# A change to a kernel

A Trainium2 kernel in raw Bass. Each change is traced through the code before it is run; then its result is given, and at the end why.

## The inputs

From the reference program:

~~~python
D_MODEL = 1024
BATCH = 1
SEQ = 256
DEPTH = 2
N_MEM = 256
A_HEADS = 4
A_QK_DIM = 64
A_V_DIM = 2 * A_QK_DIM
A_QK_COLS = A_HEADS * 2 * A_QK_DIM
A_WIDTH = A_HEADS * A_V_DIM
POOL_WINDOWS = (2, 4, 8, 16)
POOL_GROUPS = len(POOL_WINDOWS)
POOL_GROUP_DIM = (D_MODEL // 2) // POOL_GROUPS
POOL_WIDTH = POOL_GROUPS * POOL_GROUP_DIM
EVEN_IN = 2 * A_QK_COLS + A_WIDTH + POOL_WIDTH
EVEN_MIX = A_WIDTH + POOL_WIDTH
CONV_WIDTH = 3
CONV_DIM = D_MODEL
X_HEADS = 4
X_HEAD_DIM = D_MODEL // X_HEADS
D_FF = 4 * D_MODEL
REL_BUCKETS = 32
REL_MAX_EXACT = REL_BUCKETS // 2
REL_MAX_DIST = 128
Q_BLOCK = 128
N_EVEN = (DEPTH + 1) // 2
N_ODD = DEPTH // 2
EPS = 1e-6
DEPTH_2 = 1
FOX_HEADS = 8
FOX_HEAD_DIM = 64
FOX_WIDTH = FOX_HEADS * FOX_HEAD_DIM
RET_HEADS = 4
RET_HEAD_DIM = 128
RET_WIDTH = RET_HEADS * RET_HEAD_DIM
MIX_WIDTH = FOX_WIDTH + RET_WIDTH
D_FF_2 = 4 * D_MODEL
RET_CHUNK = 128
ROPE_BASE = 10000.0
N_MOD = 6
IN_COLS = 4 * FOX_WIDTH + FOX_HEADS + 4 * RET_WIDTH
def setup_inputs(seed=0):
    out = dict(first_inputs(seed))
    for name, value in second_inputs(seed + 1).items():
        if name != "x":
            out[name + "_2"] = value
    return out
def setup_inputs(seed=0):
    import zlib
    import numpy as np
    out = dict(_drawn_inputs(seed))
    spreads = {}
    factors = {'mem_norm_g': 8.0,
     'norm_xattn_g': 8.0,
     'final_norm_g': 2.728,
     'lambda_q1': 8.0,
     'subln_g': 4.621,
     'q_norm_gain_2': 8.0,
     'k_norm_gain_2': 8.0,
     'fox_out_gain_2': 30.102,
     'ret_out_gain_2': 27.244}
    for name, (base, spread) in spreads.items():
        noise = np.random.default_rng([zlib.crc32(name.encode()), seed]).standard_normal(out[name].shape)
        drawn = base * np.exp(spread * noise) if base else spread * noise
        out[name] = __import__('jax').numpy.asarray(drawn.astype(out[name].dtype))
    for name, factor in factors.items():
        out[name] = (out[name] * factor).astype(out[name].dtype)
    return out
~~~

## The kernel

This version passes the check below. Parts that the changes do not touch are left out, as marked.

~~~python
from contextlib import ExitStack
import math
import numpy as np
import concourse.bass as bass
from concourse import mybir
F32 = mybir.dt.float32
F32R = mybir.dt.float32r
BF16 = mybir.dt.bfloat16
ALU = mybir.AluOpType
ACT = mybir.ActivationFunctionType
AX_X = mybir.AxisListType.X
P = 128
D = 1024
S = 256
T = S // P
KC = D // P
NB = 512
HC = KC // 2
HALF = HC * NB
RING = 4
# ... lines 21 to 64 left out
UNIT = {}
# ... lines 66 to 68 left out
    UNIT[_name] = len(UNITS)
# ... lines 70 to 75 left out
ORDER = []
# ... lines 77 to 84 left out
POS = {half: p for p, half in enumerate(ORDER)}
# ... lines 86 to 90 left out
class Signal:
    def __init__(self, sem, labels):
        self.sem = sem
# ... lines 94 to 96 left out
    def at(self, label):
        return self.sem, self.value[label]
    def up(self, label):
        assert self.order[self.raised] == label, (self.order[self.raised], label)
        self.raised += 1
        return self.sem, 1
def constants():
# ... lines 104 to 126 left out
    decay = np.where(diff[:, None, :] >= 0,
# ... lines 128 to 141 left out
def program(nc, ctx, d, out):
    def sb(name, shape, dt=F32):
        return ctx.enter_context(nc.sbuf_tensor(name, shape, dt))
    def sem(name):
        return ctx.enter_context(nc.semaphore(name))
    def signal(name, labels):
        return Signal(sem(name), labels)
    raw = sb("raw", [P, RING, HC, NB])
    hi = sb("hi", [P, RING, HC, NB], F32R)
    lo = sb("lo", [P, RING, HC, NB], F32R)
    xt = sb("xt", [P, KC, 2, S], F32R)
    xt_hi, xt_lo = xt[:, :, 0, :], xt[:, :, 1, :]
    yt_hi = sb("yt_hi", [P, KC, S], F32R)
    yt_lo = sb("yt_lo", [P, KC, S], F32R)
    with nc.sbuf_tensor("mt", [P, KC, 2, S], F32R) as mt:
        mt_hi, mt_lo = mt[:, :, 0, :], mt[:, :, 1, :]
    late = sb("late", [P, 4096])
# ... lines 159 to 162 left out
    ident = sb("ident", [P, P])
# ... lines 164 to 175 left out
    lam = sb("lam", [P, 8])
# ... lines 177 to 181 left out
    gain_col, q_scale = sb("gain_col", [P, KC]), sb("q_scale", [P, T])
    ps = ctx.enter_context(nc.psum_tensor("ps", [P, 8, NB], F32))
# ... lines 184 to 191 left out
    def cut(ap, a):
        return ap.rearrange("p (a b) -> p a b", a=a)
# ... lines 194 to 199 left out
    kv_k, kv_v = w(5120, KC, S), w(7168, T, D)
# ... lines 201 to 203 left out
    gain, gain_rows = w(9216, D), w(9216, P)[0:KC]
    pool_t, a_t = w(10240, 4, S), w(10240, 2, 4, P)
    bucket_m, rel, bias_row = w(10368, 384), w(10752, 4), w(10756, 384)
    diff_o, diff_sq = w(0, 4, S), w(1024, 4, S)
    cq_t, p_t = w(0, KC, S), w(2048, 2, 4, P)
# ... lines 209 to 217 left out
    k_aug, q_aug = late[:, 0:1040], late[:, 1040:2080]
    k_aug = k_aug.rearrange("p (t a b) -> p t a b", t=T, a=8)
    q_aug = q_aug.rearrange("p (t a b) -> p t a b", t=T, a=8)
    head_sq = late[:, 2080:3104].rearrange("p (a b) -> p a b", a=2)
# ... lines 222 to 224 left out
    lf_z, lf_a = late[:, 3104:3360], late[:, 3360:3616]
    lf_nat, cum_junk = late[:, 3616:3632], late[:, 3632:3648]
    mean_sq, tot_sq = late[:, 3648:3712], late[:, 3712:3728]
    head_r, ff_raw = late[:, 3728:3792], late[:, 3792:3856]
    mod_t = (w(3200, P)[0:24], late[0:24, 3856:3984])
    e0, e1a, e1b = cut(hn[:, 0, :], 8), cut(hn[:, 1, :], 4), late[:, 0:1024].rearrange("p (a b) -> p a b", a=4)
    e_t0, e_t1 = w(8192, 8, P), late[:, 1040:3088].rearrange("p (a b) -> p a b", a=16)
    fo_nat, ro_nat = w(9216, T, NB), w(8192, T, NB)
    rq_nat, rk_nat = w(6144, T, NB), w(0, T, NB)
    rq_t, rk_t, rv_nat = w(5120, 4, S), w(6144, 4, S), w(7168, T, NB)
    ret_p, decay_m = w(2048, 4, S + P), w(1024, 4, S)
    gate_m_row, scale_f_row, shift_f_row, gate_f_row = w(0, D), w(10240, D), w(4096, D), w(7168, D)
    gated = w(5120, 2 * T, NB)
    mod_dram = nc.dram_tensor("mod_rows", (48, P), F32, kind="Internal").ap()
    def mod_row(n):
        return bass.AP(tensor=mod_dram.tensor, offset=n * D, ap=[[0, P], [1, D]])
# ... lines 241 to 253 stand in the diff
    bias_stored, out_stored = sem("bias_stored"), sem("out_stored")
    stat_tiles = [(n, t) for n in STATS for t in range(T)]
    norm_tiles = [(n, t) for n in NORMS for t in range(T)]
    EARLY = [("mix0", t) for t in range(T)] + [("mem", t) for t in range(T)]
    SQ_ORDER = []
    for _n in STATS:
        if _n not in ("final", "mix2"):
            SQ_ORDER += [(_n, t, b) for t in range(T) for b in range(2)]
    ROOT_ORDER = [(n, t) for n, t, b in SQ_ORDER if b == 1]
    squares = signal("squares_summed", SQ_ORDER)
    mean_done = signal("mean_done", [x for x in ROOT_ORDER if x[0] != "mlp2"])
# ... lines 265 to 271 stand in the diff
    set_up = sem("constants_set")
    bias_masked = signal("bias_masked", [0, 1])
    pool_y_ready = signal("pool_y_ready", [0, 1])
    YT = [("pool", 0), ("pool", 1), ("diff", 0), ("diff", 1), ("conv", 0), ("conv", 1)]
    yt_ready = signal("yt_ready", YT)
    yt_hi_ready = signal("yt_hi_ready", YT[0:4] + [("x0", hd) for hd in range(4)] + YT[4:6]
                         + [("x1", hd) for hd in range(4)]
# ... lines 279 to 281 left out
    GROUPS = [(name, g) for name in ("d", "x0", "x1") for g in range(4)]
# ... lines 283 to 305 left out
    mod_turned, mod_stored = signal("mod_turned", [0, 1]), sem("mod_stored")
# ... lines 307 to 334 left out
    fill_count = [0] * 8
    def fill(label):
        return fills[label][1]
    def read(label):
        n, _, k = fills[label]
        return freed[n], k
    def free(label):
# ... lines 342 to 349 stand in the diff
    for _u in range(NU):
        name = NAME[_u]
        if (name in ("q0", "q1")
                or (name == "conv" and (_u - UNIT["conv"]) % 3 == 0)
                or (name in ("mlp0", "mlp1", "mlp2") and (_u - UNIT[name]) % 4 < 2
                    and (int(name[3]), (_u - UNIT[name]) // 4, (_u - UNIT[name]) % 4) not in BY_TILE)):
            MERGED.append(_u)
# ... lines 357 to 361 left out
    def _(pe):
        XT, YT_, MT = (xt_hi, xt_lo, xt), (yt_hi, yt_lo), (mt_hi, mt_lo, mt)
        def claim(n, label):
            if claims[n]:
                pe.wait_ge(freed[n], claims[n])
            claims[n] += 1
            fills[label] = (n, None, claims[n])
            return ps[:, n, :]
        def filled_by(mm, label):
            n, _, k = fills[label]
            fill_count[n] += 1
            fills[label] = (n, (filled[n], fill_count[n]), k)
            mm.then_inc(filled[n], 1)
        def used(mm, u, b, label=None):
            p = POS[(u, b)]
            mm.then_inc(half_used, 1)
            if label is not None:
                n, _, k = fills[label]
                fills[label] = (n, (half_used, p + 1), k)
        def need(u, b):
            pe.wait_ge(lo_ready, split_count(POS[(u, b)]))
# ... lines 383 to 385 left out
        def unit_w(u, x, banks, waits=((), ()), hooks={}):
            for b in range(2):
                slot = POS[(u, b)] % RING
                for j in range(4):
# ... lines 390 to 394 left out
                    if b == 0 and j % 2 == 0:
                        claim(banks[j // 2], ("u", u, j // 2))
                    o = ps[:, banks[j // 2], (j % 2) * S:(j % 2 + 1) * S]
                    for k in range(HC):
                        c = b * HC + k
                        for n, (xs, ws) in enumerate(((x[0], hi), (x[0], lo), (x[1], hi))):
                            mm = pe.matmul(o, ws[:, slot, k, j * P:(j + 1) * P], xs[:, c, :],
                                           start=(c == 0 and n == 0 and j % 2 == 0),
                                           stop=(c == KC - 1 and n == 2), skip_group_check=True)
                    if b == 1 and j == 1:
                        filled_by(mm, ("u", u, 0))
                used(mm, u, b, ("u", u, 1) if b else None)
# ... lines 407 to 428 left out
        def tile_half(u, b, x, t, n, first, last, hooks={}, key=None, lower=None):
            slot = POS[(u, b)] % RING
            for k in range(HC):
                if key + (k,) in hooks:
                    hooks[key + (k,)]()
                c = b * HC + k
                for i, (xs, ws) in enumerate(((x[0], hi), (x[0], lo), (x[1], hi))):
                    if lower is not None and k == 0 and i == 2:
                        pe.wait_ge(*lower)
                    mm = pe.matmul(ps[:, n, :], xs[:, c, t * P:(t + 1) * P], ws[:, slot, k, :],
                                   start=(first and k == 0 and i == 0), stop=(last and k == HC - 1 and i == 2),
                                   skip_group_check=True)
            return mm
# ... lines 442 to 483 left out
        def transposes(n, t):
            pe.wait_ge(*normed.at((n, t)))
            for j in range(2):
                o = claim(turn_bank(t, j), (n, t, j))
                for k in range(HC):
                    c = j * HC + k
                    mm = pe.transpose(o[:, k * P:(k + 1) * P], hn[:, t, c * P:(c + 1) * P], ident[:, :])
                filled_by(mm, (n, t, j))
        def transposes_by_half(n, t):
            for j in range(2):
                pe.wait_ge(*rows_ready.at((n, t, j)))
                o = claim(turn_bank(t, j), (n, t, j))
                for k in range(HC):
                    c = j * HC + k
                    mm = pe.transpose(o[:, k * P:(k + 1) * P], hn[:, t, c * P:(c + 1) * P], ident[:, :])
                filled_by(mm, (n, t, j))
# ... lines 500 to 507 left out
        def turn_probs(grp, e, heads, tiles, part=0, n=6):
            o = claim(n, ("t", grp, part))
            for i, (a, b) in enumerate([(a, b) for a in heads for b in tiles]):
                mm = pe.transpose(o[:, i * P:(i + 1) * P], e[:, a, b * P:(b + 1) * P], ident[:, :])
            filled_by(mm, ("t", grp, part))
        def head_sums(name, halves, sq):
            pe.wait_ge(set_up, 4)
            pe.wait_ge(*hsq.at(name))
            o = claim(4, ("h", name))
            n = halves.shape[1]
            for t in range(T):
                for c in range(4):
                    mm = pe.matmul(o[:, (4 * t + c) * n:(4 * t + c + 1) * n],
                                   sq[:, c, t * P:(t + 1) * P], halves, start=True, stop=True,
                                   skip_group_check=True)
            filled_by(mm, ("h", name))
        def head_back(name, wide=None):
            pe.wait_ge(*hinverse.at(name))
            for b in range(2):
                o = claim(4 + b, ("b", name, b))
                for c in (2 * b, 2 * b + 1):
                    for t in range(T):
# ... lines 530 to 532 left out
                        mm = pe.matmul(o[:, (c % 2) * S + t * P:(c % 2) * S + (t + 1) * P],
                                       r, ident[:, :], start=True, stop=True, skip_group_check=True)
                filled_by(mm, ("b", name, b))
        def mod_turn(n, b):
            def run():
                pe.wait_ge(*mod_ready.at(n))
                o = claim(b, ("mod", n))
                filled_by(pe.transpose(o[0:24, 0:P], mod[:, 24 * n:24 * n + 24], ident[:, :]), ("mod", n))
# ... lines 541 to 561 stand in the diff
                pe.wait_ge(*rstd_done.at(("mix0", t)))
                c = stat_tiles.index(("mix0", t))
# ... lines 564 to 592 stand in the diff
        evicted(UNIT["l0_u"])
        for g in range(4):
            n = g // 2
            if g % 2 == 0:
                claim(4 + n, ("pool_t", n))
            for t in range(T):
                mm = pe.matmul(ps[:, 4 + n, (g % 2) * S + t * P:(g % 2 + 1) * S], u_nat[:, t, g * P:(g + 1) * P],
                               pool_m[:, t, g, t * P:], start=(t == 0), stop=(t == T - 1), skip_group_check=True)
            if g % 2 == 1:
                filled_by(mm, ("pool_t", n))
        def pooled():
            for g in range(4):
                n = g // 2
                if g % 2 == 0:
                    pe.wait_ge(*read(("pool_t", n)))
                    claim(6 + n, ("pool_y", n))
                mm = pe.matmul(ps[:, 6 + n, (g % 2) * S:(g % 2 + 1) * S], pool_w[:, g, :], pool_t[:, g, :],
                               start=True, stop=True, skip_group_check=True)
                if g % 2 == 1:
                    filled_by(mm, ("pool_y", n))
        unit_x(UNIT["l0_v"], XT, (2, 3),
               hooks={(0, 1): turn("mem")[0], (1, 0): turn("mem")[1], (1, 1): pooled})
        evicted(UNIT["l0_q"])
        evicted(UNIT["l0_k"])
        def diff_scores(g):
            def run():
                hg, qt = g // 2, g % 2
                nk = P * (qt + 1)
                for s in range(2):
                    o = claim(4 + s, ("s", ("d", g), s))
                    r = slice(64 * s, 64 * s + 64)
                    for a in range(2):
                        mm = pe.matmul(o[:, a * S:a * S + nk], q_t[r, 2 * hg + a, qt * P:(qt + 1) * P],
                                       k_t[r, 2 * hg + a, 0:nk], start=True, stop=True, skip_group_check=True)
                    filled_by(mm, ("s", ("d", g), s))
# ... lines 628 to 633 left out
        def diff_values(g):
            def run():
# ... lines 636 to 639 left out
                if qt == 0:
                    claim(7, ("o", ("d", hg)))
                for a in range(2):
                    for kt in range(qt + 1):
                        mm = pe.matmul(ps[:, 7, a * S + qt * P:a * S + (qt + 1) * P],
                                       v_nat[:, kt, (2 * hg + a) * P:(2 * hg + a + 1) * P],
                                       a_t[:, g % 2, a * (qt + 1) + kt, :],
                                       start=(kt == 0), stop=(kt == qt), skip_group_check=True)
# ... lines 648 to 705 left out
        def cross_out(x, more={}):
            uo, waits, hooks, _ = cross(x)
            late = [("o", (x, 2)), ("o", (x, 3))]
# ... lines 709 to 772 left out
        def forget_sums():
            pe.wait_ge(loaded["const2"], 16)
# ... lines 775 to 836 left out
        def fox_values(qt, b):
            def run():
# ... lines 839 to 843 left out
                for hd in range(8):
                    for kt in range(qt + 1):
                        p = e_t0[:, hd, :] if qt == 0 else e_t1[:, 2 * hd + kt, :]
                        mm = pe.matmul(o[:, hd * 64:(hd + 1) * 64], p, fv_nat[:, kt, hd * 64:(hd + 1) * 64],
                                       start=(kt == 0), stop=(kt == qt), skip_group_check=True)
                filled_by(mm, ("no", "fo", qt))
            return run
        def nat_turned(label, ready, src, t, b):
            def run():
                pe.wait_ge(*ready)
                o = claim(b, label)
                for k in range(4):
                    mm = pe.transpose(o[:, k * P:(k + 1) * P], src[:, t, k * P:(k + 1) * P], ident[:, :])
                filled_by(mm, label)
            return run
        unit_x(UNIT["rk"], XT, (0, 1), hooks={(0, 0): together(fox_turned(0, 6), fox_turned(1, 7)),
# ... lines 860 to 863 left out
        unit_x(UNIT["rv"], XT, (2, 3), hooks={(0, 0): fox_turned(5, 6), (0, 1): fox_values(1, 7), (1, 0): mod_turn(1, 6),
                                              (1, 1): together(*rq_turned)})
        def ret_scores(a):
            def run():
# ... lines 868 to 870 left out
                o = claim(4 + a, ("rs", a))
                pe.matmul(o[:, 0:S], rk_t[:, a, 0:P], rq_t[:, a, :], start=True, stop=True, skip_group_check=True)
                filled_by(pe.matmul(o[:, S:S + P], rk_t[:, a, P:S], rq_t[:, a, P:S], start=True, stop=True,
                                    skip_group_check=True), ("rs", a))
            return run
        unit_x(UNIT["fog"], XT, (0, 1), hooks={(0, 1): together(*rk_turned), (1, 0): together(ret_scores(0), ret_scores(1)),
                                               (1, 1): together(ret_scores(2), ret_scores(3))})
        def ret_values(qt, b):
            def run():
                for t in range(qt + 1):
                    pe.wait_ge(*read(("u", UNIT["rv"], t)))
                o = claim(b, ("no", "ro", qt))
                for a in range(4):
                    pe.wait_ge(*decayed.at((a, 1)))
                    for kt in range(qt + 1):
                        p = ret_p[:, a, qt * P:(qt + 1) * P] if kt == 0 else ret_p[:, a, S:S + P]
                        mm = pe.matmul(o[:, a * P:(a + 1) * P], p, rv_nat[:, kt, a * P:(a + 1) * P],
                                       start=(kt == 0), stop=(kt == qt), skip_group_check=True)
                filled_by(mm, ("no", "ro", qt))
# ... lines 890 to 892 left out
        unit_x(UNIT["rg"], XT, (2, 3), hooks={(0, 1): together(ret_values(0, 4), ret_values(1, 5)),
                                              (1, 0): mixed_turned["fo", 0], (1, 1): mixed_turned["fo", 1]})
        def late_heads(t):
            return lambda: pe.wait_ge(*read(("mixed", "ro", t)))
        pair(UNIT["out2"], ((read(("mixed", "fo", 0)), read(("mixed", "fo", 1))), ()),
             {(0, 0, 1): mixed_turned["ro", 0], (0, 1, 0): mixed_turned["ro", 1],
              (1, 0, 0): late_heads(0), (1, 0, 1): late_heads(1),
              (1, 1, 1, 3): lambda: transposes_by_half("mlp2", 0)})
# ... lines 901 to 914 stand in the diff
            if p == 6:
                sp.dma_start(flat(pool_w), d["pool_w"]).then_inc(loaded["pool"], 16)
                sp.dma_start(work[:, 5120:7168], d["pool"]).then_inc(loaded["pool"], 16)
            if p >= RING:
                sp.wait_ge(lo_ready, split_count(p - RING))
            sp.dma_start(raw[:, p % RING], d["weights"][2 * u + b]).then_inc(landed[p % RING], 16)
        last = UNIT["mlp2"] + 14
        for t in range(T):
            for n in range(2):
                sp.wait_ge(*read(("u", last + n, t)))
                blk = slice(n * NB, (n + 1) * NB)
                sp.dma_start(out[t * P:(t + 1) * P, blk], h[:, t, blk]).then_inc(out_stored, 16)
        sp.wait_ge(out_stored, 64)
    @block.scalar
    def _(act):
        steps = [0]
        halves = [0]
        def step(ins):
            steps[0] += 1
            ins.then_inc(act_step, 1)
            act.wait_ge(act_step, steps[0])
        def landings(p):
# ... lines 937 to 951 stand in the diff
            act.wait_ge(landed[p % RING], 16 * landings(p))
            if p >= RING:
                act.wait_ge(half_used, p - RING + 1)
            if ORDER[p][0] - UNIT["out2"] in (0, 1):
                gains = "retg" if ORDER[p][1] else "foxg"
                for k in range(HC):
                    ins = act.activation(hi[:, p % RING, k], raw[:, p % RING, k], ACT.Copy, scale=col(gains, k))
                ins.then_inc(hi_ready, 1)
            elif ORDER[p][0] in QUERIES:
                act.activation(hi[:, p % RING], raw[:, p % RING], ACT.Copy, scale=1.0 / 16).then_inc(hi_ready, 1)
            else:
                act.activation(hi[:, p % RING], raw[:, p % RING], ACT.Copy).then_inc(hi_ready, 1)
        def hi_in_pieces(p, name):
# ... lines 965 to 968 left out
            act.activation(hi[:, p % RING, 0:2], raw[:, p % RING, 0:2], ACT.Copy).then_inc(*hi_piece.up(name))
            act.activation(hi[:, p % RING, 2:4], raw[:, p % RING, 2:4], ACT.Copy).then_inc(hi_ready, 1)
        def refill(u, b):
            if POS[(u, b)] + RING < NH:
                hi_half(POS[(u, b)] + RING)
        def copy0(u, dst, mid=None, scale=None):
# ... lines 975 to 980 left out
            (act.activation(dst, src, ACT.Copy) if scale is None else act.activation(dst, src, ACT.Copy, scale=scale))\
                .then_inc(*free(("u", u, 0)))
            refill(u, 1)
        def low_parts(u, dst, parts=range(2)):
            for n in parts:
# ... lines 986 to 989 left out
                act.activation(dst[:, 2 * n:2 * n + 2, :], ps[:, b0:b0 + 2, S:NB], ACT.Copy)\
# ... lines 991 to 998 left out
        def sum_squares(n, t, b, src):
            c = 2 * stat_tiles.index((n, t)) + b
            junk = late[:, (2 * t + b) * NB:(2 * t + b + 1) * NB] if n == "mlp2" else hn[:, t, b * NB:(b + 1) * NB]
            act.activation(junk, src[:, b * NB:(b + 1) * NB], ACT.Square, scale=1.0 / 32,
# ... lines 1003 to 1007 left out
        def turned_hi_part(n, t, j, dst):
            act.wait_ge(*fill((n, t, j)))
            act.activation(dst[:, j * HC:(j + 1) * HC, t * P:(t + 1) * P], cut(bank((n, t, j)), HC),
                           ACT.Copy).then_inc(*turned_hi.up((n, t, j)))
# ... lines 1012 to 1014 left out
        def keep_turned(grp, dst, part=0):
# ... lines 1016 to 1018 left out
            act.activation(dst, cut(bank(label), 4)[:, 0:n, :], ACT.Copy).then_inc(*free(label))
        def head_roots(name, n, width):
            act.wait_ge(*fill(("h", name)))
            act.activation(head_inv[:, 0:n], bank(("h", name))[:, 0:n], ACT.Sqrt, bias=eps[:, :], scale=1.0 / width)\
                .then_inc(*free(("h", name)))
        def mod_kept(n):
            act.wait_ge(*fill(("mod", n)))
            act.activation(mod_t[n], bank(("mod", n))[0:24, 0:P], ACT.Copy).then_inc(*free(("mod", n)))
        def split_hi(label, dst, src, *wait):
            act.wait_ge(*wait)
            act.activation(dst, src, ACT.Copy).then_inc(*yt_hi_ready.up(label))
        act.dma_start(ident[:, :], d["ident"]).then_inc(loaded["ident"], 16)
        act.dma_start(gain_rows, d["gains"][0].rearrange("(c p) -> c p", c=KC)).then_inc(loaded["gain_mix0"], 16)
        act.dma_start(bucket_m[0:BUCKETS, :], d["bucket"]).then_inc(loaded["rel"], 16)
        act.dma_start(rel[0:BUCKETS, :], d["rel_bias"]).then_inc(loaded["rel"], 16)
# ... lines 1034 to 1055 stand in the diff
        for pad in (ff_hi, ff_lo):
            act.activation(pad[:, 64:], ident[:, 0:120], ACT.Copy).then_inc(pad_set, 1)
        act.wait_ge(*lam_sums.at(1))
        for n in range(2):
            act.activation(lam[:, 2 + n:3 + n], lam[:, n:n + 1], ACT.Exp).then_inc(*lam_exp.up(n))
        first_rstd = stat_tiles.index(("mix0", 0))
        copy0(UNIT["l0_u"], u_nat[:, 0, :], lambda: act.wait_ge(*rstd_done.at(("mix0", 0))),
# ... lines 1063 to 1065 left out
        act.activation(key_scale, bank("key_scale")[:, 0:S], ACT.Copy).then_inc(*free("key_scale"))
        act.wait_ge(loaded["mem"], 32)
        for t in range(T):
            for b in range(2):
                sum_squares("mem", t, b, mem_rows[:, t, :])
        stream(UNIT["l0_k"])
        for b in range(2):
            act.wait_ge(*fill(("pool_t", b)))
            act.activation(pool_t[:, 2 * b:2 * b + 2, :], cut(bank(("pool_t", b)), 2), ACT.Copy)\
# ... lines 1075 to 1077 left out
        turned_hi_parts("mem", 0, mt_hi)
        turned_hi_parts("mem", 1, mt_hi)
        act.wait_ge(*fill(("u", UNIT["l0_v"], 0)))
        act.activation(v_nat[:, 0, :], bank(("u", UNIT["l0_v"], 0)), ACT.Copy,
                       scale=rstd[:, first_rstd:first_rstd + 1]).then_inc(*free(("u", UNIT["l0_v"], 0)))
        for b in range(2):
            label = ("pool_y", b)
            act.wait_ge(*fill(label))
            for a in range(2):
                g = 2 * b + a
                ins = act.activation(pool_y[:, g, :], cut(bank(label), 2)[:, a, :], ACT.Copy,
                                     scale=col("pool_scale", g))
            ins.then_inc(*free(label))
            split_hi(("pool", b), yt_hi[:, 2 * b:2 * b + 2, :], pool_y[:, 2 * b:2 * b + 2, :],
                     *read(label))
        def diff_exps(g):
# ... lines 1094 to 1096 left out
            for s in range(2):
                for a in range(2):
                    n = 4 * g + 2 * s + a
                    ins = act.activation(e[:, s, a, 0:nk], e[:, s, a, 0:nk], ACT.Exp, bias=shift[:, n:n + 1],
                                         accum_out=total[:, n:n + 1])
            ins.then_inc(*diff_exp.up(g))
        def diff_keep(g):
            keep_turned(("d", g), a_t[:, g % 2, 0:2 * (g % 2 + 1), :])
        def diff_out(hg):
            label = ("o", ("d", hg))
            act.wait_ge(*fill(label))
            act.activation(diff_o[:, 2 * hg:2 * hg + 2, :], cut(bank(label), 2), ACT.Copy).then_inc(*free(label))
# ... lines 1109 to 1122 left out
        act.activation(kv_k[:, 4:6, :], cut(bank(("u", kv0 + 1, 0)), 2), ACT.Copy).then_inc(*free(("u", kv0 + 1, 0)))
# ... lines 1124 to 1172 left out
        def cross(x):
            u, uo = UNIT["q" + x[1]], UNIT["o" + x[1]]
            def exps(hd):
                act.wait_ge(*shift_ready.at((x, hd)))
                e = cut(hn[:, hd // 2, (hd % 2) * NB:(hd % 2 + 1) * NB], 2)
                for t in range(T):
                    n = 2 * hd + t
                    ins = act.activation(e[:, t, :], cut(bank(("s", (x, hd))), 2)[:, t, :], ACT.Exp,
                                         bias=shift[:, n:n + 1], accum_out=total[:, n:n + 1])
                ins.then_inc(*free(("s", (x, hd))))
            def keep(hd):
                act.wait_ge(*fill(("t", (x, hd))))
                act.activation(p_t[:, hd % 2], cut(bank(("t", (x, hd))), 4), ACT.Copy).then_inc(*free(("t", (x, hd))))
# ... lines 1186 to 1247 left out
        act.wait_ge(loaded["ff"], 16)
        act.activation(ff_hi[:, 0:64], ff_raw, ACT.Copy).then_inc(*ff_hi_ready.up(0))
# ... lines 1250 to 1271 left out
        for t in range(T):
            act.wait_ge(*fin_r.at(("1", t)))
            act.activation(h[:, t, :], hgn[:, t, :], ACT.Copy, scale=rstd[:, 14 + t:15 + t]).then_inc(*h_scaled.up(t))
# ... lines 1275 to 1288 left out
        act.wait_ge(loaded["const2"], 16)
        act.wait_ge(*lf_step.at("a"))
        act.activation(lf_a[0:8], lf_a[0:8], ACT.Exp, scale=-1.0).then_inc(*lf_act.up("exp"))
        act.wait_ge(*lf_act.at("exp"))
        act.activation(lf_a[0:8], lf_a[0:8], ACT.Ln, bias=tri_m[0:8, P - 1:P]).then_inc(*lf_act.up("ln"))
        head_squares("fq", 0, ("u", UNIT["fq"], 0), 64)
        act.wait_ge(*fill("lf"))
        act.activation(lf_nat, bank("lf")[:, 0:16], ACT.Copy).then_inc(*free("lf"))
        head_squares("fq", 1, ("u", UNIT["fq"], 1), 64)
        refill(UNIT["fq"], 0)
        def aug_kept(t):
            act.wait_ge(*gk_ready.at(0))
            for i in range(2):
                label = ("aug", "fk", t, i)
                act.wait_ge(*fill(label))
                act.activation(fk_t[0:65, 4 * i:4 * i + 4, t * P:(t + 1) * P], cut(bank(label)[0:65], 4), ACT.Copy,
                               scale=gk[0:65, :]).then_inc(*free(label))
# ... lines 1306 to 1308 left out
        def tile_copy(u, t, dst):
            label = ("u", UNIT[u], t)
            act.wait_ge(*fill(label))
            act.activation(dst, bank(label), ACT.Copy).then_inc(*free(label))
        tile_copy("fv", 0, fv_nat[:, 0, :])
        def fox_exps(g):
# ... lines 1315 to 1317 left out
            for i, hd in enumerate(heads):
                n = 8 * qt + hd
                dst = e0[:, hd, :] if qt == 0 else (e1a if hd < 4 else e1b)[:, hd % 4, :]
                ins = act.activation(dst, bank(("fs", g))[:, i * nk:(i + 1) * nk], ACT.Exp, bias=shift[:, n:n + 1],
                                     accum_out=total[:, n:n + 1])
            ins.then_inc(*free(("fs", g)))
        def fox_kept(n):
# ... lines 1325 to 1327 left out
            act.activation(dst, cut(bank(label), 4), ACT.Copy).then_inc(*free(label))
# ... lines 1329 to 1349 left out
        def rope_kept(x, t, dst):
            label = ("rt", x, t)
            act.wait_ge(*fill(label))
            act.activation(dst[:, :, t * P:(t + 1) * P], cut(bank(label), 4), ACT.Copy).then_inc(*free(label))
# ... lines 1354 to 1382 left out
        hi_in_pieces(POS[(UNIT["mlp2"], 1)], "mlp2")
# ... lines 1384 to 1386 left out
    def _(dve):
        steps = [0]
        halves = [0]
        def step(ins, wait=True):
            steps[0] += 1
            ins.then_inc(vec_step, 1)
            if wait:
                dve.wait_ge(vec_step, steps[0])
        def lo_chunk(p, k):
# ... lines 1396 to 1410 stand in the diff
            dve.wait_ge(hi_ready, split_count(p))
            if ORDER[p][0] - UNIT["out2"] in (0, 1):
                gains = "retg" if ORDER[p][1] else "foxg"
                for k in range(HC):
                    ins = dve.scalar_tensor_tensor(lo[:, p % RING, k], raw[:, p % RING, k], col(gains, k),
                                                   hi[:, p % RING, k].bitcast(F32), ALU.mult, ALU.subtract)
                ins.then_inc(lo_ready, 1)
                return
            if ORDER[p][0] in QUERIES:
                dve.scalar_tensor_tensor(lo[:, p % RING], raw[:, p % RING], 1.0 / 16, hi[:, p % RING].bitcast(F32),
                                         ALU.mult, ALU.subtract).then_inc(lo_ready, 1)
                return
            dve.tensor_tensor(lo[:, p % RING], raw[:, p % RING], hi[:, p % RING].bitcast(F32), ALU.subtract)\
                .then_inc(lo_ready, 1)
        def refill(u, b):
            if POS[(u, b)] + RING < NH:
                lo_half(POS[(u, b)] + RING)
        def lo_piece(p, ks, name):
            assert p == halves[0]
            if ks[1] < HC:
# ... lines 1431 to 1434 left out
            k = slice(*ks)
            ins = dve.tensor_tensor(lo[:, p % RING, k], raw[:, p % RING, k], hi[:, p % RING, k].bitcast(F32),
                                    ALU.subtract)
            if ks[1] < HC:
                step(ins, wait=False)
            else:
                ins.then_inc(lo_ready, 1)
# ... lines 1442 to 1444 left out
        def copy1(u, dst, mid=None, scale=None):
# ... lines 1446 to 1451 left out
            (dve.tensor_copy(dst, src) if scale is None else dve.tensor_scalar(dst, src, scale, None, ALU.mult))\
# ... lines 1453 to 1463 left out
        def add_residual(u, n, t):
            blk = slice(n * NB, (n + 1) * NB)
# ... lines 1466 to 1473 left out
        def add_gated(u, n, t, name):
            blk = slice(n * NB, (n + 1) * NB)
            dve.wait_ge(*gated_done.at((name, t, n)))
            dve.tensor_tensor(h[:, t, blk], h[:, t, blk], gated[:, 2 * t + n, :], ALU.add).then_inc(*free(("u", u + n, t)))
        def scaled_row(n, t, src):
            c = stat_tiles.index((n, t))
            dve.wait_ge(*rstd_done.at((n, t)))
            if n == "mix0" or n == "mem" or n in GAINS:
# ... lines 1482 to 1484 left out
        def turned_lo_part(n, t, j, dst, upper):
            dve.wait_ge(*turned_hi.at((n, t, j)))
            part = (slice(None), slice(j * HC, (j + 1) * HC), slice(t * P, (t + 1) * P))
            dve.tensor_tensor(dst[part], cut(bank((n, t, j)), HC), upper[part].bitcast(F32),
                              ALU.subtract).then_inc(*free((n, t, j)))
# ... lines 1490 to 1492 left out
        def split_lo(label, part, src):
            dve.wait_ge(*yt_hi_ready.at(label))
            dve.tensor_tensor(yt_lo[part], src, yt_hi[part].bitcast(F32), ALU.subtract)\
# ... lines 1496 to 1499 left out
        def head_norm(name, x, gains, gate=None):
            for b in range(2):
                dve.wait_ge(*fill(("b", name, b)))
                for c in (2 * b, 2 * b + 1):
                    ins = dve.scalar_tensor_tensor(x[:, c, :], x[:, c, :], gains[c % len(gains)],
                                                   cut(bank(("b", name, b)), 2)[:, c % 2, :], ALU.mult, ALU.mult)
                    if c % 2 == 0:
                        step(ins, wait=False)
                ins.then_inc(*free(("b", name, b)))
            dve.wait_ge(*read(("b", name, 0)))
            dve.wait_ge(*read(("b", name, 1)))
            if gate is None:
                dve.engine_nop().then_inc(*hnormed.up(name))
            else:
                dve.tensor_tensor(x, x, gate, ALU.mult).then_inc(*hnormed.up(name))
# ... lines 1515 to 1528 stand in the diff
        dve.wait_ge(loaded["lam"], 16)
        for n in range(2):
            dve.tensor_tensor_reduce(lam_in[:, 2 * n, :], lam_in[:, 2 * n, :], lam_in[:, 2 * n + 1, :], 1.0, 0.0,
                                     ALU.mult, ALU.add, lam[:, n:n + 1]).then_inc(*lam_sums.up(n))
        step(dve.tensor_scalar(col("subln"), col("subln"), 1.0 - LAMBDA_INIT, None, ALU.mult), wait=False)
        step(dve.scalar_tensor_tensor(gk[:, :], col("qg"), 64.0 ** -0.5, col("kg"), ALU.mult, ALU.mult))
        dve.memset(gk[64:65, :], 1.0).then_inc(*gk_ready.up(0))
        b_forget = cols[:, COL["b_forget"]]
        dve.wait_ge(loaded["ident"], 16)
        dve.tensor_tensor_reduce(head_inv[:, 0:8], ident[:, 0:8], b_forget, 1.0, 0.0,
                                 ALU.mult, ALU.add, b_col[:, :]).then_inc(*b_col_ready.up(0))
        dve.wait_ge(*lam_exp.at(1))
        dve.scalar_tensor_tensor(lam[:, 4:5], lam[:, 3:4], -LAMBDA_INIT, lam[:, 2:3], ALU.add, ALU.subtract)\
            .then_inc(*lam_ready.up(0))
        first_rstd = stat_tiles.index(("mix0", 0))
        copy1(UNIT["l0_u"], u_nat[:, 1, :], lambda: dve.wait_ge(*rstd_done.at(("mix0", 1))),
              rstd[:, first_rstd + 1:first_rstd + 2])
        copy1(UNIT["l0_q"], q_t[:, 2:4, :])
        dve.wait_ge(*rstd_done.at(("mix0", 0)))
        dve.tensor_scalar(q_scale[:, :], rstd[:, first_rstd:first_rstd + T], 64.0 ** -0.5, None, ALU.mult)\
            .then_inc(*q_scaled.up(0))
        for t in range(T):
            scaled_row("mem", t, mem_rows)
# ... lines 1552 to 1560 left out
        turned_lo_parts("mem", 0, mt_lo, mt_hi)
        turned_lo_parts("mem", 1, mt_lo, mt_hi)
        for b in range(2):
            part = (slice(None), slice(2 * b, 2 * b + 2), slice(None))
# ... lines 1565 to 1568 left out
        def diff_logits(g):
# ... lines 1570 to 1572 left out
            bias = bias1 if qt else bias0
            for s in range(2):
# ... lines 1575 to 1578 left out
                dve.scalar_tensor_tensor(e[:, s, :, 0:nk], cut(bank(label), 2)[:, :, 0:nk], q_scale[:, qt:qt + 1],
                                         bias[:, 2 * hg:2 * hg + 2, 0:nk], ALU.mult, ALU.add)\
                    .then_inc(*free(label))
            cs = slice(4 * g, 4 * g + 4)
# ... lines 1583 to 1585 left out
        def diff_probs(g):
# ... lines 1587 to 1595 left out
            for a in range(2):
                ins = dve.scalar_tensor_tensor(e[:, 0, a, 0:nk], e[:, 1, a, 0:nk],
                                               inv[:, 4 * g + 2 + a:4 * g + 3 + a], e[:, 0, a, 0:nk],
                                               ALU.mult, ALU.add)
            ins.then_inc(*probs_ready.up(("d", g)))
# ... lines 1601 to 1606 left out
        label = ("u", UNIT["l0_v"], 1)
# ... lines 1608 to 1728 left out
        def cross(x):
# ... lines 1730 to 1735 left out
            def probs(hd):
# ... lines 1737 to 1739 left out
                for t in range(T):
                    ins = dve.tensor_scalar(e[:, t, :], e[:, t, :], inv[:, 2 * hd + t:2 * hd + t + 1], None, ALU.mult)
                    if t == 0:
                        step(ins, wait=False)
                ins.then_inc(*probs_ready.up((x, hd)))
# ... lines 1745 to 1768 left out
        def ada_columns(load):
            dve.wait_ge(ada_landed, 16 * (load + 1))
            for n in range(ADA_COLS):
                c = ADA_COLS * load + n
                ins = dve.tensor_tensor_reduce(ada[:, n, :], ada[:, n, :], c_act, 1.0, 0.0, ALU.mult, ALU.add,
                                               mod[:, c:c + 1])
            ins.then_inc(ada_used, 1)
# ... lines 1776 to 1819 left out
        for b in range(2):
# ... lines 1821 to 1834 left out
            for tap in range(3):
                for c in range(4):
                    wcol = col("conv", 8 * tap + 4 * b + c)
                    z = z_pad[:, c, tap:tap + S]
                    if tap == 0:
                        ins = dve.tensor_scalar(conv_y[:, c, :], z, wcol, None, ALU.mult)
                    else:
                        ins = dve.scalar_tensor_tensor(conv_y[:, c, :], z, wcol, conv_y[:, c, :], ALU.mult,
                                                       ALU.add)
                    step(ins, wait=(c == 3))
# ... lines 1845 to 1927 left out
        dve.wait_ge(*fill("ff"))
        dve.tensor_scalar(lf_z[0:8], bank("ff")[0:8, 0:S], b_col[0:8, :], None, ALU.add).then_inc(*free("ff"))
        dve.wait_ge(*read("ff"))
# ... lines 1931 to 1951 left out
        label = ("u", UNIT["fv"], 1)
# ... lines 1953 to 1994 left out
        label = ("u", UNIT["rv"], 1)
# ... lines 1996 to 1998 left out
        def decay(a):
# ... lines 2000 to 2018 left out
        dve.wait_ge(loaded["decay"], 16)
# ... lines 2020 to 2048 left out
    def _(gp):
# ... lines 2050 to 2070 left out
        gp.wait_ge(*read("bias_row"))
        gp.dma_start(row_dram, bias_row[0:4, :]).then_inc(bias_stored, 16)
        gp.dma_start(cols[:, :], d["cols"]).then_inc(loaded["consts"], 16)
        gp.dma_start(lam_in, d["lam"].to_broadcast((P, 4, 64))).then_inc(loaded["lam"], 16)
        for t in range(T):
            gp.dma_start(mem_rows[:, t, :], d["mem"][t * P:(t + 1) * P, :]).then_inc(loaded["mem"], 16)
# ... lines 2077 to 2083 left out
        gp.wait_ge(loaded["ident"], 16)
        gp.tensor_copy(ident_bf[:, :], ident[:, :]).then_inc(set_up, 1)
        roots("mem")
        gp.wait_ge(bias_stored, 32)
        for dst, offset, n in ((bias1, P - 1, S), (bias0, S - 1, P)):
            src = bass.AP(tensor=rows_dram.tensor, offset=offset, ap=[[383, P], [384 * P, 4], [1, n]])
            gp.dma_start(dst, src).then_inc(loaded["bias"], 16)
        next_gain("mem", "x0")
        gp.wait_ge(loaded["bias"], 32)
# ... lines 2093 to 2118 left out
        gp.dma_start(ff_raw, d["ff"].rearrange("p a b -> p (a b)")).then_inc(loaded["ff"], 16)
# ... lines 2120 to 2124 left out
        gp.dma_start(w(10240, 512), d["second"]).then_inc(loaded["const2"], 16)
# ... lines 2126 to 2160 left out
        gp.dma_start(flat(decay_m), d["decay"]).then_inc(loaded["decay"], 16)
# ... lines 2162 to 2178 left out
def kernel(**inputs):
# ... lines 2180 to 2183 left out
    weights = {"ab_in": a["ab_w_in"][0], "conv_in": a["conv_w_in"][0], "conv_out": a["conv_w_out"][0],
# ... lines 2185 to 2225 left out
~~~

## The check

Each version is built for the chip and then run in the instruction-level simulator with its race detector on. The run must end, and the outputs must be finite and agree with the reference within bounds. A version can fail by a data race, a semaphore race, a deadlock, NaN or inf, wrong values, a read of memory that it has not written, or a refusal by the build. The simulator fills memory that was never written with NaN and refuses most reads of bytes that still belong to an earlier tile. The race detector takes semaphore waits and drains, with what follows from them, as order. Queue order serves between TensorE's matmuls and transposes, except in the row-tile case below; on another engine it does not order a compute instruction's write after an earlier compute instruction's read, whatever the distance. It also counts as data races, when nothing orders them, two engines on one PSUM bank and 32-partition quadrant, reads included; two matmuls from different row tiles of one tiling mode into one bank and quadrant; and two Pool instructions in which different Q7 cores both read or both write the same 16 partitions, the cores being counted from each operand's start partition. A wait on an engine's compute instruction covers its earlier compute instructions. Most reads of SBUF or PSUM bytes last written under another tensor's name are refused, padding included.

## Change 1, to the kernel above

~~~diff
--- before.py
+++ after.py
@@ -241,13 +241,13 @@
     row_dram = nc.dram_tensor("bias_row_store", (4, 384), F32, kind="Internal").ap()
     rows_dram = nc.dram_tensor("bias_rows", (4, P, 384), F32, kind="Internal").ap()
     landed = [sem(f"half_landed{n}") for n in range(RING)]
-    chunk_landed = [sem(f"first_chunk_landed{n}") for n in range(2 * HC)]
+    chunk_landed = [sem(f"first_chunks_landed{n}") for n in range(HC)]
     hi_ready, lo_ready = sem("hi_ready"), sem("lo_ready")
     half_used = sem("half_used")
     filled = [sem(f"bank_filled{n}") for n in range(8)]
     freed = [sem(f"bank_freed{n}") for n in range(8)]
     ada_landed, ada_used = sem("ada_landed"), sem("ada_used")
-    loads = (["x0_0", "x0_1", "x1", "ident", "mem", "consts", "rel", "lam", "pool", "bias", "c", "ff", "const2", "decay",
+    loads = (["x0", "x1", "ident", "mem", "consts", "rel", "lam", "pool", "bias", "c", "ff", "const2", "decay",
               "scale_m", "shift_m", "gate_m", "scale_f", "shift_f", "gate_f"]
              + ["gain_" + g for g in GAINS])
     loaded = {name: sem("loaded_" + name) for name in loads}
@@ -265,7 +265,8 @@
     rstd_done = signal("rstd_done", ROOT_ORDER)
     normed = signal("normed", [x for x in norm_tiles if x[0] not in ("mix0", "mix2", "mlp2")])
     turned_hi = signal("transposed_hi", [(n, t, j) for n, t in norm_tiles if n != "mix0" for j in range(2)])
-    x_hi = signal("first_rows_hi", [(t, j, r) for j in range(2) for t in range(T) for r in range(2)])
+    x_hi, x_lo = signal("first_rows_hi", range(KC)), signal("first_rows_lo", range(0, KC, 2))
+    zeroed = sem("zeroed")
     q_scaled = signal("query_scale", [0])
     pad_set = sem("pad_set")
     vec_step, act_step = sem("vector_step"), sem("scalar_step")
@@ -342,8 +343,6 @@
         return freed[fills[label][0]], 1
     def bank(label):
         return ps[:, fills[label][0], :]
-    def first_bank(t, j, r):
-        return 4 + 2 * j + r if t == 0 else 2 + 2 * j + r
     def turn_bank(t, j):
         return 4 + 2 * (T - 1 - t) + j
     MERGED = []
@@ -541,21 +540,38 @@
             return run
         def bias_rows():
             pe.wait_ge(loaded["rel"], 32)
-            o = claim(6, "bias_row")
+            o = claim(3, "bias_row")
             filled_by(pe.matmul(o[0:4, 0:384], rel[0:BUCKETS, :], bucket_m[0:BUCKETS, :], start=True, stop=True),
                       "bias_row")
-        def first_lo(k):
-            return lambda: pe.wait_ge(lo_ready, k + 1)
         def first_rows(t):
-            for j in range(2):
-                pe.wait_ge(loaded[f"x0_{j}" if t == 0 else "x1"], 16)
-                for r in range(2):
-                    label = ("mix0", t, j, r)
-                    o = claim(first_bank(t, j, r), label)
-                    for k in range(2):
-                        c = j * HC + 2 * r + k
-                        mm = pe.transpose(o[:, k * P:(k + 1) * P], h[:, t, c * P:(c + 1) * P], ident[:, :])
-                    filled_by(mm, label)
+            pe.wait_ge(loaded[f"x{t}"], 16)
+            for n in range(HC):
+                o = claim(4 + n, ("mix0", n)) if t == 0 else ps[:, 4 + n, :]
+                for k in range(2):
+                    c = 2 * n + k
+                    mm = pe.transpose(o[:, (2 * k + t) * P:(2 * k + t + 1) * P], h[:, t, c * P:(c + 1) * P],
+                                      ident[:, :])
+                if t == T - 1:
+                    filled_by(mm, ("mix0", n))
+        def first_unit(u):
+            for c in range(KC):
+                b, k = c // HC, c % HC
+                pe.wait_ge(lo_ready, c + 1)
+                pe.wait_ge(*(x_lo.at(c) if c % 2 == 0 else read(("mix0", c // 2))))
+                for t in range(T):
+                    if c == 0:
+                        claim(t, ("u", u, t))
+                    for i, (xs, ws) in enumerate(((xt_hi, hi), (xt_hi, lo), (xt_lo, hi))):
+                        mm = pe.matmul(ps[:, t, :], xs[:, c, t * P:(t + 1) * P], ws[:, POS[(u, b)], k, :],
+                                       start=(c == 0 and i == 0), stop=(c == KC - 1 and i == 2),
+                                       skip_group_check=True)
+                    if c == KC - 1 and t == 0:
+                        filled_by(mm, ("u", u, 0))
+                if k == HC - 1:
+                    used(mm, u, b, ("u", u, 1) if b else None)
+        def zero_products(n):
+            for _ in range(n):
+                pe.matmul(ps[:, 2, 0:P], late[:, 0:P], late[:, P:2 * P], start=True, stop=True, skip_group_check=True)
         def key_scales():
             o = claim(6, "key_scale")
             for t in range(T):
@@ -564,29 +580,17 @@
                 mm = pe.matmul(o[:, t * P:(t + 1) * P], rstd[:, c:c + 1].to_broadcast((P, P)), ident[:, :],
                                start=True, stop=True, skip_group_check=True)
             filled_by(mm, "key_scale")
+        pe.wait_ge(zeroed, 1)
+        zero_products(5)
         pe.wait_ge(loaded["ident"], 16)
         pe.wait_ge(loaded["gain_mix0"], 16)
         o = claim(3, "gain_col")
         filled_by(pe.transpose(o[:, 0:KC], gain_rows, ident[0:KC, 0:KC]), "gain_col")
         first_rows(0)
-        u = UNIT["l0_u"]
-        for b in range(2):
-            if b == 1:
-                bias_rows()
-            for t in range(T):
-                if t == 1:
-                    if b == 0:
-                        first_rows(1)
-                    for r in range(2):
-                        pe.wait_ge(*read(("mix0", 1, b, r)))
-                if b == 0:
-                    claim(t, ("u", u, t))
-                mm = tile_half(u, b, XT, t, t, b == 0, b == 1,
-                               {(b, 0, k): first_lo(HC * b + k) for k in range(HC)}, (b, t))
-                if b == 1 and t == 0:
-                    filled_by(mm, ("u", u, 0))
-                if t == 1:
-                    used(mm, u, b, ("u", u, 1) if b else None)
+        bias_rows()
+        first_rows(1)
+        zero_products(3)
+        first_unit(UNIT["l0_u"])
         unit_w(UNIT["l0_q"], XT, (2, 3))
         unit_w(UNIT["l0_k"], XT, (0, 1), hooks={(0, 2): key_scales})
         pe.wait_ge(loaded["pool"], 32)
@@ -901,14 +905,12 @@
         mlp(2, "mlp2", by_tile=True)
     @block.sync
     def _(sp):
-        for j in range(2):
-            half = slice(j * NB, (j + 1) * NB)
-            sp.dma_start(h[:, 0, half], d["x"][0:P, half]).then_inc(loaded[f"x0_{j}"], 16)
+        for t in range(T):
+            sp.dma_start(h[:, t, :], d["x"][t * P:(t + 1) * P, :]).then_inc(loaded[f"x{t}"], 16)
         for p, (u, b) in enumerate(ORDER[0:2]):
-            if p == 1:
-                sp.dma_start(h[:, 1, :], d["x"][P:S, :]).then_inc(loaded["x1"], 16)
-            for k in range(HC):
-                sp.dma_start(raw[:, p, k], d["weights"][2 * u + b][:, k]).then_inc(chunk_landed[HC * p + k], 16)
+            for n in range(2):
+                ks = slice(2 * n, 2 * n + 2)
+                sp.dma_start(raw[:, p, ks], d["weights"][2 * u + b][:, ks]).then_inc(chunk_landed[2 * p + n], 16)
         for p, (u, b) in enumerate(ORDER):
             if p < 2:
                 continue
@@ -937,15 +939,13 @@
             return p // RING + (p % RING > 1)
         def hi_chunk(p, k):
             halves[0] = p + 1
-            act.wait_ge(chunk_landed[HC * p + k], 16)
+            act.wait_ge(chunk_landed[2 * p + k // 2], 16)
             act.activation(hi[:, p, k], raw[:, p, k], ACT.Copy).then_inc(hi_ready, 1)
-        def first_hi(t, j, r):
-            act.wait_ge(*fill(("mix0", t, j, r)))
-            for k in range(2):
-                c = j * HC + 2 * r + k
-                ins = act.activation(xt_hi[:, c, t * P:(t + 1) * P], bank(("mix0", t, j, r))[:, k * P:(k + 1) * P],
-                                     ACT.Copy, scale=gain_col[:, c:c + 1])
-            ins.then_inc(*x_hi.up((t, j, r)))
+        def first_hi(c):
+            label = ("mix0", c // 2)
+            act.wait_ge(*fill(label))
+            act.activation(xt_hi[:, c, :], cut(bank(label), 2)[:, c % 2, :], ACT.Copy, scale=gain_col[:, c:c + 1])\
+                .then_inc(*x_hi.up(c))
         def hi_half(p):
             assert p == halves[0]
             halves[0] += 1
@@ -1034,22 +1034,20 @@
         act.wait_ge(*fill("gain_col"))
         act.activation(gain_col[:, :], bank("gain_col")[:, 0:KC], ACT.Copy).then_inc(*free("gain_col"))
         act.wait_ge(*read("gain_col"))
-        for p in range(2):
-            first_hi(0, p, 0)
-            hi_chunk(p, 0)
-            first_hi(0, p, 1)
-            for k in range(1, HC):
-                hi_chunk(p, k)
-            for r in range(2):
-                first_hi(1, p, r)
-        act.wait_ge(*fill("bias_row"))
-        act.activation(bias_row[0:4, :], bank("bias_row")[0:4, 0:384], ACT.Copy).then_inc(*free("bias_row"))
+        first_hi(0)
+        first_hi(1)
+        for c in range(KC):
+            hi_chunk(c // HC, c % HC)
+            if c == 0:
+                act.wait_ge(*fill("bias_row"))
+                act.activation(bias_row[0:4, :], bank("bias_row")[0:4, 0:384], ACT.Copy).then_inc(*free("bias_row"))
+            if c + 2 < KC:
+                first_hi(c + 2)
         for k in range(2, RING):
             hi_half(k)
         act.dma_start(gain, d["gains"][1:2, :].to_broadcast((P, D))).then_inc(loaded["gain_mem"], 16)
         for t in range(T):
-            for load in (("x0_0", "x0_1") if t == 0 else ("x1",)):
-                act.wait_ge(loaded[load], 16)
+            act.wait_ge(loaded[f"x{t}"], 16)
             for b in range(2):
                 sum_squares("mix0", t, b, h[:, t, :])
         act.wait_ge(loaded["ident"], 16)
@@ -1396,15 +1394,12 @@
             halves[0] = p + 1
             dve.wait_ge(hi_ready, HC * p + k + 1)
             dve.tensor_tensor(lo[:, p, k], raw[:, p, k], hi[:, p, k].bitcast(F32), ALU.subtract).then_inc(lo_ready, 1)
-        def first_lo(t, j, r):
-            dve.wait_ge(*x_hi.at((t, j, r)))
-            ts = slice(t * P, (t + 1) * P)
-            for k in range(2):
-                c = j * HC + 2 * r + k
-                ins = dve.scalar_tensor_tensor(xt_lo[:, c, ts], bank(("mix0", t, j, r))[:, k * P:(k + 1) * P],
-                                               gain_col[:, c:c + 1], xt_hi[:, c, ts].bitcast(F32), ALU.mult,
-                                               ALU.subtract)
-            ins.then_inc(*free(("mix0", t, j, r)))
+        def first_lo(c):
+            label = ("mix0", c // 2)
+            dve.wait_ge(*x_hi.at(c))
+            dve.scalar_tensor_tensor(xt_lo[:, c, :], cut(bank(label), 2)[:, c % 2, :], gain_col[:, c:c + 1],
+                                     xt_hi[:, c, :].bitcast(F32), ALU.mult, ALU.subtract)\
+                .then_inc(*(x_lo.up(c) if c % 2 == 0 else free(label)))
         def lo_half(p):
             assert p == halves[0]
             halves[0] += 1
@@ -1515,14 +1510,13 @@
         def recip_total(first, n):
             cs = slice(first, first + n)
             step(dve.reciprocal(inv[:, cs], total[:, cs]))
-        for p in range(2):
-            first_lo(0, p, 0)
-            lo_chunk(p, 0)
-            first_lo(0, p, 1)
-            for k in range(1, HC):
-                lo_chunk(p, k)
-            for r in range(2):
-                first_lo(1, p, r)
+        dve.memset(late[:, 0:2 * P], 0.0).then_inc(zeroed, 1)
+        first_lo(0)
+        first_lo(1)
+        for c in range(KC):
+            lo_chunk(c // HC, c % HC)
+            if c + 2 < KC:
+                first_lo(c + 2)
         for k in range(2, RING):
             lo_half(k)
         dve.wait_ge(loaded["consts"], 16)
~~~

### Trace

1. The hunks in order.
- Semaphores: `chunk_landed` goes from 8 to 4; `x0_0`, `x0_1` become `x0`.
- Signals: `x_hi` is labelled 0..7, new `x_lo` is labelled 0, 2, 4, 6, new `zeroed`.
- `first_bank` is removed.
- TensorE definitions: `bias_row` moves from bank 6 to bank 3; `first_rows` uses banks 4..7, one fill per bank; new `first_unit` (banks 0, 1); new `zero_products` (bank 2, reads `late[:, 0:256]`).
- TensorE order: `zeroed` wait, 5 zero products, `gain_col`, `first_rows(0)`, `bias_rows()`, `first_rows(1)`, 3 zero products, `first_unit`.
- Sync queue: whole-row `x` loads; weights in two-chunk pieces.
- ScalarE: `hi_chunk` semaphore index; `first_hi(c)` per column chunk.
- ScalarE order: new loop, `bias_row` copy after `hi_chunk(0, 0)`; waits on `x0`, `x1`.
- VectorE: `first_lo(c)` per chunk.
- VectorE order: memset of `late[:, 0:256]`, new loop.

2. Loads. For p=0, n=0,1 the pieces are k=0:2 and 2:4 on `chunk_landed[0]`, `[1]`; for p=1 on `[2]`, `[3]`. `hi_chunk` waits on `chunk_landed[2 * p + k // 2]`: (0,0) and (0,1) give 0, (0,3) gives 1, (1,3) gives 3. Each semaphore has one DMA and a wait for 16, so no other increment can meet it. `x0` and `x1` have one DMA each, awaited in `first_rows(t)` and before `sum_squares`.

3. Zero products. Is `late` written before TensorE reads it? `dve.memset(late[:, 0:2 * P], 0.0).then_inc(zeroed, 1)` and `pe.wait_ge(zeroed, 1)` order it, under the name `late`. `mt` is closed before `late` is allocated, so the two may share bytes. The first printed `mt_hi` writes are `turned_hi_parts("mem", ...)`, whose part waits on the fill of a later transpose; that wait covers the eight zero products. Bank 2 is unclaimed, but no other engine touches it at this point, and its next claim in `unit_w(UNIT["l0_q"], XT, (2, 3))` is TensorE behind TensorE with `start=True` on full rows. The operands are fp32 SBUF into PSUM, which is legal.

4. Bank 3. `gain_col` is claim 1. `bias_rows` is claim 2 and waits `freed[3] >= 1`, raised by ScalarE's `gain_col` copy, its first compute instruction. `l0_q` later claims bank 3 and waits for 2, raised by the `bias_row` copy. Counts agree.

5. Layout of banks 4..7. For n=0: t=0 writes c=0 to columns 0:128 and c=1 to 256:384; t=1 writes c=0 to 128:256 and c=1 to 384:512. For n=3, k=1, t=1: c=7 in bank 7, columns 384:512. `cut(bank, 2)[:, c % 2, :]` is columns 0:256 or 256:512, that is both row tiles of chunk c, matching `xt_hi[:, c, :]` of 256 columns. All 512 columns are written before `filled_by` at t=1. Each bank gets one `free`, from `first_lo` at odd c, against one claim.

6. `first_unit` waits. `lo_ready >= c + 1` comes from `lo_chunk`, which waits `hi_ready >= HC * p + k + 1`. c=0 waits `x_lo.at(0)`, c=1 waits `freed[4] >= 1`, c=6 waits `x_lo.at(6)`, c=7 waits `freed[7] >= 1`. Each comes from `first_lo(c)`, itself behind `x_hi.at(c)`, so both `xt` halves are ordered. The sync loop over `enumerate(ORDER[0:2])` fills slots 0 and 1, which `POS[(u, b)]` names for this unit. `used` fires at c=3 and c=7, twice as before. `start` is set at c=0, i=0 in each of banks 0 and 1.

7. Cycle check. TensorE needs `zeroed` (VectorE's first instruction), `freed[3]` and DMAs before it fills banks 4..7. ScalarE needs those fills only. VectorE needs `x_hi` and `hi_ready` from ScalarE. Labels are raised in list order: `x_hi` 0, 1, 2, ..., 7; `x_lo` 0, 2, 4, 6. No engine waits on something behind it. The bodies of `split_count` and `Signal.__init__` are left out.

8. Two readers of one bank. In the old code `first_hi(t, j, r)` issued both reads of its bank and raised `x_hi` on the last one; `first_lo` waited for that, so ScalarE had left the bank before VectorE entered. Does the new code keep them apart? Both chunks 2n and 2n+1 now live in bank 4+n, and `x_hi.up(c)` is raised after each chunk.
ScalarE: `first_hi(0)` reads bank 4, columns 0:256, raises `x_hi` to 1. `first_hi(1)` waits only `fill(("mix0", 0))`, already met, and reads bank 4, columns 256:512.
VectorE: `first_lo(0)` waits `x_hi.at(0)`, value 1, and reads bank 4, columns 0:256. Its only earlier instruction is the memset.
That wait covers `first_hi(0)`, not `first_hi(1)`. In the other direction, ScalarE has no wait on `x_lo` or on any VectorE semaphore before `first_hi(1)`. Both read bank 4 on all 128 partitions, so all four quadrants are shared. The Trainium skill, page "PSUM — Partial Sum Buffer", states that a ScalarE read and a VectorE read on one bank and quadrant collide even at disjoint columns. The check counts two engines on one bank and quadrant as a data race, reads included. Nothing printed orders this pair.

9. Later trips. ScalarE runs hi(0), hi(1), chunk0, bias, hi(2), chunk1, hi(3), chunk2, hi(4). VectorE runs lo(0), lo(1), lo_chunk0, lo(2), lo_chunk1, lo(3). `first_lo(2)` reads bank 5 after `x_hi >= 3` and `hi_ready >= 1`, both raised before `first_hi(3)`, which reads bank 5 with no wait on VectorE. Last pair: `first_lo(6)` follows `lo_chunk` c=4 (`hi_ready >= 5`) and `x_hi >= 7`, while `first_hi(7)` follows `hi_chunk` c=5; bank 7 is shared unordered. The odd case is ordered: `first_lo(1)` waits `x_hi >= 2`, after ScalarE's last read of bank 4.

10. Remaining neighbours. `gain_col` is read by `first_hi` after `act.wait_ge(*read("gain_col"))`, and by VectorE through `x_hi`. The `bias_row` copy reads bank 3, which no other engine uses until `freed[3] >= 2`. `key_scales` claims bank 6 after `freed[6] >= 1` from `first_lo(5)`. `xt_lo` and `xt_hi` slices are disjoint per chunk.

11. Weighing. Steps 2 to 7 and 10 close: semaphore counts, layout and first reads hold, and no cycle forms. Steps 8 and 9 show a missing order that exists on every schedule, since no semaphore path links `first_lo(0)` and `first_hi(1)`. It comes at the start of the kernel, before any output value matters. The forecast is a data race reported as a PSUM bank conflict on bank 4 between ScalarE's `first_hi(1)` and VectorE's `first_lo(0)`.

Verdict before the run: it fails with a data race (chance of passing: 5 in 100).

### Result

The version failed with a data race.

~~~text
PsumBankConflict: PSUM bank conflict (core 0): DVE READ(ps) and the earlier Activation READ(ps) both use PSUM bank 4, partitions 0-31, and nothing orders them: the earlier instruction is Activation instruction #7 and engine DVE is only synchronized with Activation instructions through #6.
Prior Instruction I-6976 : ACT Activation wait:S[bank_filled4]>=1 out=[dt.float32r@xt_set+512:[[4096, 128], [1, 256]]] in=[dt.float32@ps_set+2304:[[4096, 128], [1, 256]], 0, dt.float32@gain_col_set+1:[[8, 128], [1, 1]], 0] func=ActivationFunctionType.Copy  update:S[first_rows_hi]++1
Current Instruction I-8176 : DVE TensorScalarPtr wait:S[first_rows_hi]>=1 out=[dt.float32r@xt_set+256:[[4096, 128], [1, 256]]] in=[dt.float32@ps_set+2048:[[4096, 128], [1, 256]], dt.float32@gain_col_set:[[8, 128], [1, 1]], dt.float32@xt_set:[[4096, 128], [1, 256]]] op0=AluOpType.mult reverse0=False op1=AluOpType.subtract reverse1=False apply_transpose=False is_tensor_scalar_addr=False is_scalar_tensor_tensor=True is_tensor_tensor_scan=False negate_second_output=False  update:S[first_rows_lo]++1
~~~

## Trying a fix

Steps 8 and 9 found this fault: Activation #7 is `first_hi(1)` on `bank_filled4`, and the DVE read waiting `first_rows_hi` >= 1 is `first_lo(0)`. The repair makes `first_lo` await the bank's odd chunk, covering banks 4 to 7 without holding ScalarE.

~~~diff
--- before.py
+++ after.py
@@ -1397,5 +1397,5 @@
         def first_lo(c):
             label = ("mix0", c // 2)
-            dve.wait_ge(*x_hi.at(c))
+            dve.wait_ge(*x_hi.at(c | 1))
             dve.scalar_tensor_tensor(xt_lo[:, c, :], cut(bank(label), 2)[:, c % 2, :], gain_col[:, c:c + 1],
                                      xt_hi[:, c, :].bitcast(F32), ALU.mult, ALU.subtract)\
~~~

With `c | 1`, `first_lo` waits for counts 2, 4, 6 and 8, so both ScalarE reads of a bank precede both VectorE reads. No cycle arises: in this stretch ScalarE waits for DMAs, its own copies and TensorE fills, and those fills need VectorE only for `zeroed`. Labels and free counts stay unchanged. The remaining risk is a hidden fault, such as reuse of `late` or a count in left-out lines. Chance of passing: 90 in 100.

The patched version passed the check.

The run confirms that holding `first_lo` until the odd chunk is read clears the reported conflict; the check found no hidden fault, though nothing was run on a chip. The patch cures the fault and keeps the change whole. It gives up the overlap of each even `first_lo` with the odd `first_hi` of the same bank, which was the hazard itself. For banks 5 to 7 it also holds the even `first_lo`, and what VectorE has behind it, until ScalarE has finished the `hi_chunk` that stands between its two reads of the bank; that overlap was harmless. A ScalarE wait on `x_lo` before each odd `first_hi` is another possible place, untried.

## Why change 1 failed

The deciding rule stands in the check and in the Trainium skill, page "PSUM — Partial Sum Buffer": two engines may not be on one bank and quadrant at once, reads included, even at disjoint columns. Before the change, `first_hi(t, j, r)` raised `x_hi` on its last read of the bank. On a chip, if the reads overlap in time, that page reports a `PSUM_COLLISION` error and mostly wrong data (not run).

The trace in hindsight. Step 8 decided it and named the pair, the bank and the missing wait. In step 7, "ScalarE needs those fills only" is too narrow: ScalarE also waits on the fills of `gain_col` and `bias_row` and on `chunk_landed`. None of these depends on something behind it, so the finding of no cycle stands.

Step 9 carried the overlap on to the later banks, naming banks 5 and 7. The failing run stopped at bank 4, so it did not show them; the patched version passed with the one wait in `first_lo` that serves banks 4 to 7.

Some steps rested on lines left out. Step 7 said so for `split_count` and `Signal.__init__`; the message confirms the value 1 used in step 8. Step 6 took slots 0 and 1 for `l0_u` from an unprinted `ORDER`, and step 3 used the unprinted body of `turned_hi_parts`. The patched version keeps the memset, the bank layout and the waits of `first_unit`, and its pass bears these out in the simulator only.

To carry over. When a change makes a per-chunk signal finer than the PSUM bank that holds the chunks, check that waits order every access of one engine to that bank and quadrant against every access of the other. A wait by the second engine for the first engine's last access does this; waits in both directions, where the accesses take turns, do it too. Disjoint columns and read-only access do not keep ScalarE and VectorE apart.
